# A change to a kernel

A Trainium2 kernel in raw Bass. Each change is traced through the code before it is run; then its result is given, and at the end why.

## The inputs

From the reference program:

~~~python
D_MODEL = 1024
BATCH = 1
SEQ = 256
DEPTH = 2
DEC_BATCH = 8
DEC_SEQ = 1
PAST_LEN = 2048
PAGE_SIZE = 128
GDN_HEADS = 4
GDN_DK = 128
GDN_DV = 128
GDN_CONV = 4
MLA_HEADS = 8
MLA_Q_LORA = 256
MLA_KV_LORA = 128
MLA_NOPE = 64
MLA_ROPE = 32
MLA_VDIM = 64
ROPE_BASE = 10000.0
ATTN_BLOCK = 128
ML_HEADS = 4
ML_DK = 64
ML_DV = 128
CHUNK = 64
D_FF = 2816
FFN_CONV = 3
NORM_EPS = 1e-6
GDN_QK = GDN_HEADS * GDN_DK
GDN_V = GDN_HEADS * GDN_DV
GDN_QKV = 2 * GDN_QK + GDN_V
MLA_QHEAD = MLA_NOPE + MLA_ROPE
MLA_V = MLA_HEADS * MLA_VDIM
MLA_SCALE = MLA_QHEAD ** -0.5
ML_QK = ML_HEADS * ML_DK
ML_V = ML_HEADS * ML_DV
ML_QKV = 2 * ML_QK + ML_V
IN_SIZES = (GDN_QKV, GDN_HEADS, GDN_HEADS, GDN_V, MLA_Q_LORA, MLA_KV_LORA, MLA_ROPE, ML_QKV, ML_HEADS, ML_HEADS, ML_V, 3 * D_MODEL)
IN_WIDTH = sum(IN_SIZES)
kernel_name = 'hybrid_gdn_mla_mlstm_convffn_step'
~~~

The reference program's inputs, by name, type and shape:

~~~text
x_prompt: float32 [1, 256, 1024]
x_sample: float32 [8, 1, 1024]
cache_kv_latent: float32 [2, 160, 128, 128]
cache_k_rope: float32 [2, 160, 128, 32]
state_gdn_conv: float32 [2, 8, 3, 1536]
state_gdn_S: float32 [2, 8, 4, 128, 128]
state_mlstm_C: float32 [2, 8, 4, 64, 128]
state_mlstm_n: float32 [2, 8, 4, 64]
state_mlstm_m: float32 [2, 8, 4]
state_ffn_conv: float32 [2, 8, 2, 2816]
page_table: int32 [8, 16]
norm1_g: float32 [2, 1024]
w_in: float32 [2, 1024, 7088]
gdn_conv_w: float32 [2, 4, 1536]
gdn_A_log: float32 [2, 4]
gdn_dt_bias: float32 [2, 4]
gdn_norm_g: float32 [2, 128]
mla_q_norm_g: float32 [2, 256]
mla_w_uq: float32 [2, 256, 768]
mla_kv_norm_g: float32 [2, 128]
mla_w_uk: float32 [2, 128, 512]
mla_w_uv: float32 [2, 128, 512]
ml_b_i: float32 [2, 4]
ml_b_f: float32 [2, 4]
ml_norm_g: float32 [2, 128]
w_branch_a: float32 [2, 512, 1024]
w_branch_b: float32 [2, 512, 1024]
w_branch_c: float32 [2, 512, 1024]
w_out: float32 [2, 1024, 1024]
norm2_g: float32 [2, 1024]
ffn_w_up: float32 [2, 1024, 5632]
ffn_conv_w: float32 [2, 3, 2816]
ffn_conv_b: float32 [2, 2816]
ffn_w_down: float32 [2, 2816, 1024]
final_norm_g: float32 [1024]
~~~

## The kernel

This version passes the check below. Parts that the changes do not touch are left out, as marked.

~~~python
from contextlib import ExitStack
import numpy as np
import concourse.bass as bass
from concourse import mybir
F32 = mybir.dt.float32
I32 = mybir.dt.int32
U32 = mybir.dt.uint32
ALU = mybir.AluOpType
ACT = mybir.ActivationFunctionType
AX_X = mybir.AxisListType.X
P = 128
D, KT = 1024, 8
L = 2
TP, NB = 256, 8
TT = TP + NB
# ... lines 16 to 18 left out
FFC = 22
# ... lines 20 to 23 left out
EPS = 1e-6
# ... lines 25 to 28 left out
SLOTS = 8
N_IN = 33
UNITS = N_IN + 24 + 12 + 8 + 2 * FFC + FFC
C_ID, C_ONE, C_INC, C_LVL = 0, 128, 256, 384
# ... lines 33 to 36 left out
SB = 19
Q_N1, Q_N2, Q_CW = 0, 8, 16
Q_GN, Q_QN, Q_KN, Q_MN = 64, 65, 67, 68
Q_FW, Q_FB, Q_NF = 69, 135, 157
Q_ROW = 165
N_PAR = 169
# ... lines 43 to 61 left out
LAST_PIECE = [k + 1 == len(PIECES) or PIECES[k + 1] != e for k, e in enumerate(PIECES)]
# ... lines 63 to 67 left out
def schedule():
    s, piece = [], [0]
    def add(name, n=1, reader="A", first=0):
        s.extend((name, i, reader) for i in range(first, first + n))
    def half(n):
        for _ in range(n):
            name, i, _, reader = PIECES[piece[0]]
            if LAST_PIECE[piece[0]]:
                s.append((name, i, reader))
            piece[0] += 1
# ... lines 78 to 84 left out
    for j in LAST_LEVELS:
# ... lines 86 to 91 left out
            add("kvT"); add("vvT", 1, "V")
# ... lines 93 to 99 stand in the diff
    s.extend(("bcN", i, "V") for i in (2, 3, 4, 5, 1, 0)); half(2)
    add("mkvT"); add("mvvT", 1, "V"); half(2)
# ... lines 102 to 130 left out
def turn_banks():
    first_page = {("ltr", 0): ("ss", 0), ("ltr", 16): ("ss", 1)}
    early = {e[0] for e in EARLY}
    bank_of, before, user, turn, held, mixed = {}, {}, {}, {8: -1, 6: -1, 2: -1}, set(), False
    for name, i, _ in SCHED:
        mixed = name == "l2" or mixed and name != "wb"
        for e in ([first_page[name, i]] if (name, i) in first_page else []) + [(name, i)]:
# ... lines 138 to 141 left out
            first, n = (0, 8) if not mixed else (6, 2) if name in early else (0, 6)
# ... lines 143 to 151 left out
SIGNALS = dict(
    branch_c=8, c_decayed=1, c_loaded=32, conv=12, conv_state=1, conv_tanh=12, decay_exp=1,
    decay_masked=1, diag_set=3, ffn_conv=22, ffn_sconv=2, ffn_stanh=2, ffn_tail=22, ffn_tanh=22, ffn_zeros=1, fh_loaded=16,
    hidden=2, hidden_norm=16, norm_raw=16, norm_square=16, norm_sum=14, hist_loaded=16, key_copied=2, key_turned=8, **{f"lat_in{n}": 32 for n in range(8)},
# ... lines 156 to 162 stand in the diff
    st_kr=16, st_m=16, st_pc=32, st_ps=16, st_sc=128, st_sn=32, st_sa=64, st_sb=64, scores_packed=2, solve_clear=1, v_diag=1, z_tanh=4,
# ... lines 164 to 166 left out
        self.arena, self.at, self.end = arena, at, end
# ... lines 168 to 175 left out
def build(nc, a):
    with ExitStack() as ctx:
        arena = ctx.enter_context(nc.sbuf_tensor("arena", [P, ARENA], F32))
        idx_raw = ctx.enter_context(nc.sbuf_tensor("idx_raw", [P, NB], I32))
        page_row = ctx.enter_context(nc.sbuf_tensor("page_row", [P, NB], U32))
        banks = ctx.enter_context(nc.psum_tensor("banks", [P, 8, 512], F32))
        fix = Region(arena, 0, ARENA)
        x = fix.take3(KT, TT)
        hn = fix.take3(KT, TT)
        ring = fix.take(SLOTS * 1024)
        const = fix.take(N_CONST)
        par = fix.take(N_PAR)
        same_wide = fix.take(152)
        prow = fix.take(4)
        pick, eighth = fix.take(40), fix.take(8)
# ... lines 191 to 210 left out
        ident = const[:, C_ID:C_ID + 128]
        ones = const[:, C_ONE:C_ONE + 128]
# ... lines 213 to 229 left out
        S = r.take3(NS, 128)
# ... lines 231 to 233 left out
        vd = scr[:, 0:1024].rearrange("p (n v) -> p n v", n=8)
        kvt = scr[:, 1024:1152]
# ... lines 236 to 244 left out
        raw, rms, nsum = l2sq, arena[:, a0 + 8 * TT:a0 + 9 * TT], arena[:, a0 + 9 * TT:a0 + 10 * TT]
        nsquare = arena[:, a0 + 10 * TT:a0 + 12 * TT].rearrange("p (k n) -> p k n", k=2)
# ... lines 247 to 253 left out
        cols = r.take(48)
# ... lines 255 to 260 left out
        kwpad, mvpad = r.take3(2, 32), r.take3(2, 32)
# ... lines 262 to 282 left out
        ckn, cqn = ckv, cq
# ... lines 284 to 290 stand in the diff
        ctxs = r.take3(8, 8)
# ... lines 292 to 312 left out
        krt, pp = r.take3(2, 512), r.take(512)
# ... lines 314 to 323 left out
        ends.append(r.at)
        assert max(ends) <= ARENA
        def sem(name):
            return ctx.enter_context(nc.semaphore(name))
        w_landed = [sem(f"w_landed{i}") for i in range(SLOTS)]
# ... lines 329 to 338 stand in the diff
        const_in, masks_in, idx_ready = sem("const_in"), sem("masks_in"), sem("idx_ready")
        x_in = [sem(f"x_in{i}") for i in range(4)]
        first_rows = sem("first_rows")
        blocks_set, picks_set, picks_zero = sem("blocks_set"), sem("picks_set"), sem("picks_zero")
# ... lines 343 to 348 stand in the diff
        given = {n: 0 for n in SIGNALS}
        NOUT = len(SCHED)
        def at(l, name, k):
            return signal[name], l * SIGNALS[name] + k
        def up(name, n=1):
            given[name] += n
            return signal[name], n
        def out(l, name, i=0):
            return out_ready, l * NOUT + WHERE[name, i] + 1
# ... lines 358 to 361 left out
        def read(name, i=0):
            reader, k = RANK[name, i]
            assert reads[reader] == k, (name, i, READS[reader][reads[reader]])
            reads[reader] += 1
# ... lines 366 to 371 stand in the diff
        def heads(ap, n):
# ... lines 373 to 386 left out
        def _(sp):
            units = a["weights"]
# ... lines 389 to 409 stand in the diff
                order, tile = [0], [0]
                def open_bank(name, i, *operands):
                    last = {}
                    for group in (BEFORE[name, i],) * (BEFORE[name, i] is not None) + operands:
# ... lines 414 to 428 left out
                def weights(dst, rhs, k, start=True, stop=True, needs=()):
                    for j in range(k):
                        if j < len(needs) and needs[j]:
# ... lines 432 to 438 stand in the diff
                                              start=(start and j == 0), stop=(stop and j == k - 1))
                        if part == 0:
                            assert j < k - 1
                            mm.then_inc(w_started, 1)
                        tile[0] += 1
                    return mm
                def key_weights(b, rhs, start, stop):
                    for j in range(4):
                        unit, part = divmod(l * UNITS * 8 + tile[0], 8)
                        slot = unit % SLOTS
                        if part == 0:
                            pe.wait_ge(w_landed[slot], landed[unit])
                        at_ = slot * 1024 + part * 128
# ... lines 452 to 454 left out
                        if part == 0:
                            mm.then_inc(w_started, 1)
# ... lines 457 to 462 left out
                def plain():
                    pe.sem_inc(spare["pe"], 1)
                piece, early = [0], [None]
                def half(n):
                    for _ in range(n):
                        k = piece[0]
                        name, i, parts, _ = PIECES[k]
                        first = k == 0 or LAST_PIECE[k - 1]
                        if (name, i) == ("wa", 0):
                            pe.wait_ge(*evac(l, "bcN", 5))
                        if (name, i) == ("wc", 0):
                            pe.wait_ge(*evac(l, "bcK", 3))
                        if first:
                            early[0] = open_bank(name, i)
                        rhs = oa if name == "wa" else oc if name == "wc" else hn if first else hn[:, 4:8, :]
                        if (name, i) == ("pa", 1):
                            mm = key_weights(early[0], rhs, first, LAST_PIECE[k])
                        else:
                            mm = weights(early[0][:, 0:TT], rhs, 4, first, LAST_PIECE[k])
                        if LAST_PIECE[k]:
                            in_order(name, i)
                            mm.then_inc(out_ready, 1)
                        piece[0] += 1
                def total(name, k):
# ... lines 487 to 520 left out
                def spread(name, h, row, first=0, last=TT):
# ... lines 522 to 677 left out
                for c_ in range(NCH):
                    b = claim("mqk", c_)
                    for h in range(NH):
                        mm = nc.tensor.matmul(b[:, h * P:(h + 1) * P], mk[:, h // 2, c_ * P:(c_ + 1) * P],
                                              mq[:, h, c_ * P:(c_ + 1) * P], start=True, stop=True)
# ... lines 683 to 689 stand in the diff
                    mm = nc.tensor.matmul(b[:, h * P:(h + 1) * P], vt[:, h, 0:P], pt[:, h, :], start=True, stop=True)
                mm.then_inc(out_ready, 1)
                b = claim("mc1", 0, ("mkT", 1))
# ... lines 693 to 698 left out
                def outer(j):
                    part, h = divmod(j, 4)
# ... lines 701 to 732 left out
                for i in (2, 3, 4, 5, 1, 0):
                    b = claim("bcN", i)
                    s, r_ = (32 * (i - 2), 0) if i >= 2 else (32 * (1 - i), 1)
                    nc.tensor.matmul(b[:, 0:TT], ident[s:s + 2, s + r_:s + r_ + 1].to_broadcast((2, P)), nrow[s:s + 2],
                                     start=True, stop=True).then_inc(out_ready, 1)
                half(2)
# ... lines 739 to 754 stand in the diff
                for n in range(NB):
                    for h in range(NH):
                        mm = nc.tensor.matmul(b[32 * h:32 * h + 32, 0:P], windows[:, h, 32 * n:32 * n + 32], C[:, 8 * (h // 2) + n, :],
                                              start=(n == 0), stop=(n == NB - 1), skip_group_check=True)
# ... lines 759 to 819 left out
                def values(g):
# ... lines 821 to 828 left out
                    for i in (2 * g, 2 * g + 1):
                        b = claim("pv", i, ("ptT", 3 * g + 2), ("uv", 1))
                        part = [slice(64 * j, 64 * j + 64) for j in range(2)]
# ... lines 832 to 836 left out
                        for j in range(2):
                            mm = nc.tensor.matmul(b[part[j], P:TP], v[j][1], ptt[:, 6 * i + 3 * j + 2, :], start=False, stop=True,
                                                  skip_group_check=True)
# ... lines 840 to 859 left out
                def pages(n):
                    g, s_ = divmod(n, 4)
                    pe.wait_ge(*at(l, f"lat_in{n}", 32))
                    if s_ == 0:
                        sb = open_bank("ss", g)
                    else:
                        sb = bank("ss", g)
                    for i in range(4):
                        b = claim("ltr", 4 * n + i)
                        for q in range(4):
                            r_ = 4 * i + q
                            mm = nc.tensor.transpose(b[:, q * P:(q + 1) * P], lat[n][:, r_ * P:(r_ + 1) * P], ident)
                        mm.then_inc(out_ready, 1)
                    half(1)
                    pe.wait_ge(*evac(l, "ltr", 4 * n + 2))
                    pe.wait_ge(*evac(l, "ltr", 4 * n + 3))
                    pe.wait_ge(*at(l, "key_turned", n + 1))
# ... lines 877 to 885 stand in the diff
                    else:
                        mm.then_inc(*up("page_scored"))
                def top(g):
                    pe.wait_ge(*at(l, "page_max", g + 1))
                    b = claim("mxT", g)
                    plain()
                    nc.tensor.transpose(b[0:1, 0:P], rmax[:, g:g + 1], ident).then_inc(out_ready, 1)
# ... lines 893 to 896 left out
                def turned(g):
                    if g:
                        half(1)
                    pe.wait_ge(*at(l, "page_sums", g + 1))
# ... lines 901 to 903 left out
                def context(g):
                    pe.wait_ge(*at(l, "powers_turned", g + 1))
# ... lines 906 to 944 left out
                for h in range(MH):
                    t, s_ = divmod(h, 2)
# ... lines 947 to 953 left out
                project("fg", 0, raw, needs=each("norm_raw", 8))
                total("n2", 14)
                project("fu", 0, raw)
                for j in range(1, FFC):
                    project("fg", j, hn, needs=each("hidden_norm", 8) if j == 1 else ())
                    project("fu", j, hn)
# ... lines 960 to 967 stand in the diff
            def preload():
                A(warm, ones[0:1, 0:1], ACT.Sqrt, scale=1.0 / D, bias=EPS)
            def load_par(l):
# ... lines 971 to 977 stand in the diff
                if k % 2 == 0:
                    act.wait_ge(x_in[k // 2], 16)
# ... lines 980 to 982 left out
            for l in range(L):
                reads["A"] = 0
                link, close = stepper(act, "act", l)
                def copy(dst, src, scale=1.0):
                    return A(dst, src, ACT.Copy, scale=scale)
                piece = [0]
                def half(n):
                    for _ in range(n):
                        name, i, _, reader = PIECES[piece[0]]
                        piece[0] += 1
                        if not LAST_PIECE[piece[0] - 1] or reader == "V":
                            continue
                        b = bank(name, i)
                        act.wait_ge(*out(l, name, i))
                        if name == "pm" and i < 2:
                            copy(mq[0:64, 2 * i, :], b[0:64, 0:TT])
                            last = copy(mq[64:128, 2 * i + 1, :], b[64:128, 0:TT])
                        elif name == "pm" and i < 4:
                            last = copy(mk[:, i - 2, :], b[:, 0:TT], 0.125)
                        elif name == "pm" and i < 8:
                            last = copy(mv[:, i - 4, :], b[:, 0:TT])
                        elif name == "pm":
                            last = A(mo[:, i - 8, :], b[:, 0:TT], ACT.Tanh, scale=0.5)
                        elif name == "pa" and i == 0:
                            last = copy(ckv, b[:, 0:TT])
                        elif name == "pa":
                            last = copy(cq[:, i - 2, :], b[:, 0:TT])
                        elif name == "ga":
                            last = A(mg[:, i, :], b[:, 0:TT], ACT.Tanh, scale=0.5)
                        else:
                            if name == "gb":
                                act.wait_ge(*at(l, "branch_c", i + 1))
                            last = A(gx[:, i, :], b[:, 0:TT], ACT.Tanh, scale=0.5)
                        last.then_inc(*read(name, i))
# ... lines 1017 to 1023 stand in the diff
                        copy(ci[:, j, 27:27 + TT], bank("pq", j)[:, 0:TT]).then_inc(*read("pq", j))
                    if j >= 2:
# ... lines 1026 to 1030 left out
                        A(thr[:, (j - 2) % 3, 0:TP], cvr[:, (j - 2) % 3, 0:TP], ACT.Tanh, scale=0.5).then_inc(*up("conv_tanh"))
                    if j == 2:
                        act.wait_ge(*out(l, "pG", BETA))
                        A(rows[:, R_B, :], bank("pG", BETA)[:, 0:TT], ACT.Tanh, scale=0.5).then_inc(*read("pG", BETA))
                    if j == 3:
                        act.wait_ge(*evac(l, "pG", FORGET))
                        link(A(rt[:, 2:4, :], rt[:, 0:2, :], ACT.Abs))
                        A(rt[:, 2:4, :], rt[:, 2:4, :], ACT.Exp, scale=-1.0).then_inc(*up("row_e"))
                        A(ea, prow[:, 0:1], ACT.Exp).then_inc(*up("row_ea"))
# ... lines 1040 to 1124 left out
                for c_ in range(NCH):
                    act.wait_ge(*out(l, "mkT", c_))
                    for h in range(NH):
                        k = (c_ * 6 + 5) * 4 + h
                        last = copy(kw[:, 4 * c_ + h, :], bank("mkT", c_)[:, h * 64:(h + 1) * 64], cols[:, k:k + 1])
                    last.then_inc(*read("mkT", c_))
                for c_ in range(NCH):
                    act.wait_ge(*out(l, "mvT", c_))
# ... lines 1133 to 1139 stand in the diff
                pair = bank("mc1")[:, 0:258].rearrange("p (t n) -> p t n", t=2)
                copy(c1, pair).then_inc(*read("mc1"))
                half(2)
                act.wait_ge(*evac(l, "os"))
# ... lines 1144 to 1150 left out
                A(nrow, bank("na")[:, 0:TT], ACT.Sqrt, scale=n_scale, bias=n_bias).then_inc(*read("na"))
                half(1)
                act.wait_ge(*out(l, "mn1"))
                copy(oc[:, :, P:TP], heads(bank("mn1"), P)).then_inc(*read("mn1"))
# ... lines 1155 to 1161 stand in the diff
                act.wait_ge(*out(l, "md"))
# ... lines 1163 to 1170 left out
                A(crow, crow, ACT.Sqrt, scale=1.0 / P, bias=1e-36).then_inc(*up("oc_root"))
# ... lines 1172 to 1174 left out
                for h in range(MH):
                    act.wait_ge(*out(l, "uq", h))
                    copy(qf[0:64, h, :], bank("uq", h)[0:64, 0:TT]).then_inc(*up("q_nope"))
# ... lines 1178 to 1263 left out
                for j in range(FFC):
# ... lines 1265 to 1274 left out
                    A(fth[:, j % 3, :], fcv[:, j % 3, :], ACT.Tanh, scale=0.5).then_inc(*up("ffn_tanh"))
                    if j in (SB, FFC - 1):
                        part = slice(0, SB) if j == SB else slice(SB, FFC)
                        act.wait_ge(*at(l, "ffn_sconv", 1 if j == SB else 2))
                        A(fts[:, part], fcs[:, part], ACT.Tanh, scale=0.5).then_inc(*up("ffn_stanh"))
# ... lines 1280 to 1282 left out
                    load_par(l + 1)
# ... lines 1284 to 1297 stand in the diff
                    dve.wait_ge(*square_of(k + 1))
                    if k > 1:
                        dve.wait_ge(*sum_of(k - 1))
                    tt_(nsum, nsum, nsquare[:, k % 2, :], ALU.add).then_inc(*sum_of(None))
            def norm_tile(m, k, first):
                norm_part(k, lambda c: up("norm_square") if c is None else at(m, "norm_square", first + c),
# ... lines 1304 to 1312 left out
            V.memset(n_bias, 4 * EPS).then_inc(picks_zero, 1)
# ... lines 1314 to 1318 left out
            for s, scale in ((0, 1.0 / P), (32, 1.0 / 256)):
                V.memset(n_scale[s:s + 2], scale)
                last = V.memset(n_bias[s:s + 2], EPS)
            last.then_inc(picks_zero, 1)
            dve.wait_ge(picks_zero, 2)
            for s in (0, 32):
# ... lines 1325 to 1331 stand in the diff
                    dve.wait_ge(*at(0, "norm_sum", k - 1))
                tt_(nsum, qkv[:, k, :], qkv[:, 0, :] if k == 1 else nsum, ALU.add).then_inc(*up("norm_sum"))
            for k in range(KT):
                if k % 2 == 0:
                    dve.wait_ge(x_in[k // 2], 16)
                ts(raw[:, k, :], x[:, k, :], par[:, Q_N1 + k:Q_N1 + k + 1], None, ALU.mult).then_inc(*up("norm_raw"))
# ... lines 1338 to 1352 left out
            for l in range(L):
                reads["V"] = 0
                link, close = stepper(dve, "dve", l)
                def normalise(name):
                    dve.wait_ge(*evac(l, name))
                    link(V.reciprocal(rms, rms))
                    for k in range(KT):
                        tt_(hn[:, k, :], raw[:, k, :], rms, ALU.mult).then_inc(*up("hidden_norm"))
# ... lines 1361 to 1365 left out
                V.tensor_copy(pack.rearrange("p k (q c) -> p k q c", q=4),
                              ring[:, 1024 * slot_:1024 * slot_ + 1024].rearrange("p (k q c) -> p k q c", k=KT, q=4)[:, :, :, 0:8]).then_inc(*up("packed"))
                normalise("n1")
                for j in range(2):
                    dve.wait_ge(*out(l, "pq", j))
                    tt_(ci[:, j, 27:27 + TT], bank("pq", j)[:, 0:TT], rms, ALU.mult).then_inc(*read("pq", j))
# ... lines 1372 to 1377 stand in the diff
                        if q == ALPHA:
                            ts(rt[:, 0, :], b, prow[:, 1:2], None, ALU.add).then_inc(*read("pG", q))
                        elif q == FORGET:
                            ts(rt[:, 1, :], b, prow[:, 3:4], -1.0, ALU.add, ALU.mult).then_inc(*read("pG", q))
                        else:
                            ts(rows[:, R_W, :], b, prow[:, 2:3], None, ALU.add).then_inc(*read("pG", q))
                def rows_u():
                    dve.wait_ge(*at(l, "row_e", 1))
                    e, u, d = rt[:, 2:4, :], rt[:, 4:6, :], rt[:, 6:8, :]
                    ts(u, e, 1.0, None, ALU.add).then_inc(*up("row_u"))
# ... lines 1388 to 1475 left out
                def unit(i):
# ... lines 1477 to 1516 left out
                def half(n):
                    for _ in range(n):
                        name, i, _, reader = PIECES[piece[0]]
                        piece[0] += 1
                        if LAST_PIECE[piece[0] - 1] and reader == "V":
                            if name == "pa":
                                early_pa(i)
                            elif name == "wa":
                                early_wa(i)
                            else:
                                early_wc(i)
# ... lines 1528 to 1636 left out
                tt_(mprod.rearrange("p (t s) n -> p t s n", s=2), mq_pairs[:, :, :, TP:TT],
                    mn.unsqueeze(2).to_broadcast((P, 2, 2, NB)), ALU.mult).then_inc(*up("msample_kv"))
                dve.wait_ge(*out(l, "sk"))
                stt(vnew, bank("sk")[:, 0:P], vrow_beta, vrow, ALU.mult, ALU.subtract).then_inc(*read("sk"))
                V.memset(vt[:, :, P:P + 1], 1.0).then_inc(*up("ones_column"))
                dve.wait_ge(*at(l, "mdecay_masked", 1))
                for c_ in range(NCH):
                    dve.wait_ge(*out(l, "mqk", c_))
                    tt_(pt[:, 4 * c_:4 * c_ + 4, :], dm[:, 4 * c_:4 * c_ + 4, :], heads(bank("mqk", c_), P), ALU.mult).then_inc(*read("mqk", c_))
                dve.wait_ge(*evac(l, "sk"))
                tt_(vd, vnew.unsqueeze(1).to_broadcast((P, NB, P)), eighth.unsqueeze(2).to_broadcast((P, NB, P)), ALU.mult).then_inc(*up("v_diag"))
                dve.wait_ge(*out(l, "os"))
# ... lines 1649 to 1655 stand in the diff
                    s = slot(j)
# ... lines 1657 to 1660 left out
                stt(oa, oa, par[:, Q_GN:Q_GN + 1], z, ALU.mult, ALU.mult).then_inc(*up("oa_scaled"))
                dve.wait_ge(*evac(l, "na"))
                V.reciprocal(nrow, nrow).then_inc(*up("na_root"))
# ... lines 1664 to 1678 left out
                stt(ckn, ckv, par[:, Q_KN:Q_KN + 1], bank("bcN", 1)[:, 0:TT], ALU.mult, ALU.mult).then_inc(*read("bcN", 1))
                dve.wait_ge(*out(l, "bcN", 0))
                for k in range(2):
                    last = stt(cqn[:, k, :], cq[:, k, :], par[:, Q_QN + k:Q_QN + k + 1], bank("bcN", 0)[:, 0:TT], ALU.mult, ALU.mult)
                last.then_inc(*read("bcN", 0))
# ... lines 1684 to 1690 stand in the diff
                half(2)
                dve.wait_ge(*at(l, "c_decayed", 1))
                for j in range(4):
                    dve.wait_ge(*out(l, "mout", j))
                    part, t = divmod(j, 2)
                    s = slice(8 * t + 4 * part, 8 * t + 4 * part + 4)
# ... lines 1697 to 1701 left out
                stt(oc, mo, 1.0, oc, ALU.add, ALU.mult).then_inc(*up("oc_raw"))
# ... lines 1703 to 1711 left out
                V.reciprocal(crow, crow).then_inc(*up("oc_inverse"))
                half(1)
                dve.wait_ge(*at(l, "st_ps", 16))
                V.memset(arena[:, ql_at:ql_at + 256], 0.0).then_inc(*up("query_zeros"))
                link(V.memset(arena[:, qr_at:qr_at + 1024], 0.0))
                for h in range(MH):
                    b = bank("uq", h)
                    dve.wait_ge(*out(l, "uq", h))
                    dve.wait_ge(*at(l, "q_nope", h + 1))
                    tt_(qf[64:128, h, :], b[64:128, 0:TT], rope[64:128, :], ALU.mult).then_inc(*read("uq", h))
                for i in range(4):
                    dve.wait_ge(*out(l, "bcK", i))
                    stt(oc[:, i, :], oc[:, i, :], par[:, Q_MN:Q_MN + 1], bank("bcK", i)[:, 0:TT], ALU.mult, ALU.mult).then_inc(*read("bcK", i))
# ... lines 1725 to 1727 left out
                link(tt_(q_sum, q_sin, qf[64:96, :, TP:TT], ALU.add))
# ... lines 1729 to 1736 stand in the diff
                    for h in range(4 * g, 4 * g + 4):
# ... lines 1738 to 1740 left out
                    s = slice(4 * g, 4 * g + 4)
                    V.tensor_reduce(mx[:, 0, s], ss[:, s, 0:P], AX_X, ALU.max)
                    link(V.tensor_reduce(mx[:, 1, s], ss[:, s, P:3 * P], AX_X, ALU.max))
                    ts(nmx[:, :, s], mx[:, :, s], -SCALE, None, ALU.mult).then_inc(*up("neg_max"))
                def divided(g):
                    dve.wait_ge(*at(l, "probs_raw", g + 1))
# ... lines 1747 to 1749 left out
                    tt_(ss[:, s, P:3 * P], ss[:, s, P:3 * P], smm[:, 1, s].unsqueeze(2).to_broadcast((P, 4, 2 * P)), ALU.mult).then_inc(*up("probs"))
# ... lines 1751 to 1754 left out
                for g in range(2):
                    s = slice(TP + 4 * g, TP + 4 * g + 4)
# ... lines 1757 to 1765 stand in the diff
                divided(0)
# ... lines 1767 to 1780 left out
                def pages(n):
# ... lines 1782 to 1784 left out
                    V.transpose(krt[:, n % 2, :], key[n]).then_inc(*up("key_turned"))
                    for i in (1, 3):
                        dve.wait_ge(*out(l, "ltr", 4 * n + i))
                        V.tensor_copy(ltt[:, n % 2, i, :], bank("ltr", 4 * n + i)).then_inc(*read("ltr", 4 * n + i))
# ... lines 1789 to 1806 left out
                def total(g):
# ... lines 1808 to 1872 left out
                for j in range(FFC):
# ... lines 1874 to 1890 left out
                    else:
                        link(tt_(hid[:, j, 0:TP], cv, bank("fu", j)[:, 0:TP], ALU.mult))
                        tt_(hid[:, j, 0:TP], hid[:, j, 0:TP], rms[:, 0:TP], ALU.mult)
                        tt_(us[:, j, :], bank("fu", j)[:, TP:TT], rms[:, TP:TT], ALU.mult).then_inc(*read("fu", j))
# ... lines 1895 to 1905 left out
                ts(page_row[:], page_row[:], float(NPOOL * 8), None, ALU.add).then_inc(*up("next_rows"))
                for n in range(8):
                    dve.wait_ge(*out(l, "fd", n))
# ... lines 1909 to 1925 stand in the diff
            tt_ = nc.gpsimd.tensor_tensor
            dma(const[:, 0:C_INC], a["const"][:, 0:C_INC]).then_inc(const_in, 16)
            dma(idx_raw[:], a["pages"]).then_inc(idx_ready, 16)
            def plain():
                pool.sem_inc(spare["pool"], 1)
# ... lines 1931 to 1933 left out
            def states(l):
# ... lines 1935 to 1937 left out
                for s, part in enumerate(halves):
                    dma(mn[part], row("n0", l).rearrange("p (t s n) -> p s t n", t=2, s=2)[:, s]).then_inc(*up("n_loaded", 16))
# ... lines 1940 to 1942 left out
            pool.wait_ge(x_in[3], 16)
# ... lines 1944 to 1951 left out
            for l in range(L):
# ... lines 1953 to 2030 left out
                for j in range(4):
# ... lines 2032 to 2034 left out
                    for s, part in enumerate(halves):
                        dma(row("sc_o", l).rearrange("p (t s n) -> p s t n", t=2, s=2)[:, s, t, 512 * k:512 * k + 512],
                            C[part, 8 * t + 4 * k:8 * t + 4 * k + 4, :].rearrange("p n v -> p (n v)")).then_inc(*up("st_sc", 16))
                pool.wait_ge(*evac(l, "md"))
                pool.wait_ge(*at(l, "st_ps", 16))
                for s in (64, 96):
                    nc.gpsimd.tensor_copy(kf[s:s + 32, :, 0:TP], kr[64:96, 0:TP].unsqueeze(1).to_broadcast((32, MH, TP))).then_inc(*up("key_copied"))
                    pool.wait_ge(*at(l, "key_copied", 1 + (s == 96)))
                def gather(n):
                    rows_ = bass.IndirectOffsetOnAxis(page_row[:, n:n + 1], 0)
                    nc.gpsimd.indirect_dma_start(lat[n], None, a["lat"], rows_).then_inc(*up(f"lat_in{n}", 16))
                    nc.gpsimd.indirect_dma_start(key[n], None, a["key"], rows_).then_inc(*up(f"lat_in{n}", 16))
# ... lines 2047 to 2050 left out
                for n in range(2):
                    gather(n)
                pool.wait_ge(*evac(l, "bcK", 3))
                pool.wait_ge(*at(l, "st_sc", 128))
                plain()
                for n in range(2, 4):
# ... lines 2057 to 2063 stand in the diff
                plain()
                dma(fs[:, :, 0:16], a["ffn0"][l].rearrange("p (j n) -> p j n", j=FFC)).then_inc(*up("fh_loaded", 16))
                for j in range(FFC):
                    pool.wait_ge(*evac(l, "fg", j))
                    plain()
# ... lines 2069 to 2079 left out
                if l + 1 < L:
                    plain()
                    states(l + 1)
                    pool.wait_ge(*out(l, "fd", 7))
                    pool.wait_ge(*at(l, "next_rows", 1))
# ... lines 2085 to 2090 stand in the diff
    return w.reshape(k // P, P, n // P, P).transpose(2, 1, 0, 3)
# ... lines 2092 to 2100 left out
    before = [small, qkv, zz]
# ... lines 2102 to 2108 left out
    up = tiles(w_up)
# ... lines 2110 to 2134 left out
def kernel(**inputs):
# ... lines 2136 to 2146 left out
    par = np.zeros((L, P, N_PAR), f32)
# ... lines 2148 to 2210 left out
~~~

## The check

Each version is built for the chip and then run in the instruction-level simulator with its race detector on. The run must end, and the outputs must be finite and agree with the reference within bounds. A version can fail by a data race, a semaphore race, a deadlock, NaN or inf, wrong values, a read of memory that it has not written, or a refusal by the build. The simulator fills memory that was never written with NaN and refuses most reads of bytes that still belong to an earlier tile.

## Change 1, to the kernel above

~~~diff
--- before.py
+++ after.py
@@ -93,7 +93,7 @@
         half(1)
     add("vn0"); half(1); add("s1"); add("o0"); add("ks", 1, "V"); half(1); add("vn1"); half(1); add("o1"); add("s2", 1, "V")
     add("bcM", 4, "V"); half(1); add("bcI", 4, "V"); half(1)
-    add("mkT", 2); add("mvT", 2); add("sk", 1, "V"); add("mqk", 2, "V"); add("os", 1, "V"); half(1)
+    add("mkT", 2); add("mvT", 2); add("sk", 1, "V"); add("mqk", 2, "V"); add("os", 1, "V"); half(2)
     add("mn0"); add("mc1"); half(2)
     add("out", 4, "V"); half(1); add("na"); add("out", 4, "V", 4); half(1)
     add("mn1"); add("mc2", 1, "V"); half(3)
@@ -156,7 +156,7 @@
     inverse=1, inverse_turned=1, m_loaded=64, mdecay_exp=1, mdecay_in=4, mdecay_masked=1, merged=8, mla_q=16, mla_kv=16,
     msample_kv=1, mv_diag=1, n_loaded=32, neg_max=2, new_products=1, next_rows=1,
     oa_scaled=1, oa_squares=1, oc_raw=1, oc_root=1, oc_inverse=1, oc_squares=1, ones_column=1, pads_zero=2,
-    page_max=2, powers_turned=2, page_scored=6, ctx_added=2, page_sums=2, par_loaded=80, packed=1, probs=2, probs_raw=2, qk_squares=1, q_nope=8, query_zeros=1,
+    page_max=2, powers_turned=2, page_scored=6, ctx_added=2, page_sums=2, par_loaded=16, prow_loaded=64, packed=1, probs=2, probs_raw=2, qk_squares=1, q_nope=8, query_zeros=1,
     l2_root=1, na_root=1, query_blocks=1, row_e=1, row_ea=1,
     row_ln=1, row_m=1, row_m0=1, row_u=1, rows_act=1, rows_dve=1, s_decayed=8, s_loaded=16,
     sample_pads=1, window_zero=1, sconv=1, sconv_tanh=1, silu=13, st_ckv=16, st_conv=16, st_ffn=16,
@@ -284,7 +284,7 @@
         r = Region(arena, g0, s_at)
         qr_at = r.at
         r.take(1056)
-        qr_pad = arena[:, qr_at:qr_at + 1024].rearrange("p (i g s m) -> p i g s m", i=4, g=2, s=4)
+        qr_pad = arena[:, qr_at:qr_at + 1024].rearrange("p (g s m) -> p g s m", g=2, s=4)
         ckb = r.take3(2, P)[0:32]
         snew, pnew, pnr = r.take(2)[0:32], r.take(2)[0:32], r.take(2)[0:32]
         rmax, negm, psum, rsum = r.take(2), r.take(2), r.take(2), r.take(2)
@@ -329,10 +329,10 @@
         runs, landed, total = [], [], [0] * SLOTS
         for u in range(L * UNITS):
             i, j = STREAM[2 * (u % UNITS)], STREAM[2 * (u % UNITS) + 1]
-            runs.append([(i, 0, 2)] if i % 2 == 0 and j == i + 1 else [(i, 0, 1), (j, 1, 1)])
-            total[u % SLOTS] += 16 * len(runs[-1])
+            runs.append([(i, 0, 2)] if u and i % 2 == 0 and j == i + 1 else [(i, 0, 1), (j, 1, 1)])
+            total[u % SLOTS] += 16 * len(runs[-1]) if u else 16
             landed.append(total[u % SLOTS])
-        w_started = sem("w_started")
+        w_started, first_half = sem("w_started"), sem("first_half")
         out_ready = sem("out_ready")
         read_by = {"A": sem("read_by_scalar"), "V": sem("read_by_vector")}
         own = {e: sem(f"own_{e}") for e in ("act", "dve", "pool")}
@@ -343,6 +343,8 @@
         layer_open = sem("layer_open")
         spare = {e: sem(f"spare_{e}") for e in ("pe", "pool")}
         last_square, last_root, last_norm, y_out = sem("last_square"), sem("last_root"), sem("last_norm"), sem("y_out")
+        last_inverse, last_spread, last_copy, last_scaled, last_pool = (
+            sem(f"last_{n}") for n in ("inverse", "spread", "copy", "scaled", "pool"))
         rows_clear = sem("rows_clear")
         last_sum, last_total = sem("last_sum"), sem("last_total")
         signal = {n: sem(n) for n in SIGNALS}
@@ -366,6 +368,8 @@
             return read_by[reader], 1
         def bank(name, i=0):
             return banks[:, BANK_OF[name, i], :]
+        roots, totals = cols[:, 0:3], bank("fd", 0)[:, 0:3]
+        last_rms = [bank("fd", i)[:, 0:TT] for i in (1, 2)]
         def slot(j):
             k = 8 * (j % 4) + 4 * (j // 4)
             return slice(k, k + 4)
@@ -389,21 +393,24 @@
             def load_x(i):
                 sp.dma_start(x[:, 2 * i:2 * i + 2, :].rearrange("p k n -> p (k n)"), a["x"][:, 2 * TT * i:2 * TT * (i + 1)]).then_inc(x_in[i], 16)
             sp.dma_start(par, a["par"][0]).then_inc(*up("par_loaded", 16))
-            load_x(0)
             for u in range(L * UNITS):
                 slot = (u % SLOTS) * 1024
                 if u == 1:
-                    for i in range(1, 4):
+                    for i in range(2, 4):
                         load_x(i)
                 if u >= SLOTS:
                     sp.wait_ge(w_started, u - SLOTS + 2)
                 for h, at_, n in runs[u]:
+                    if u == 0 and at_ == 0:
+                        sp.dma_start(ring[:, 0:512], units[h // 2][:, 512 * (h % 2):512 * (h % 2) + 512]).then_inc(first_half, 16)
+                        load_x(1)
+                        continue
                     sp.dma_start(ring[:, slot + 512 * at_:slot + 512 * (at_ + n)],
                                  units[u // UNITS * UNITS + h // 2][:, 512 * (h % 2):512 * (h % 2 + n)]).then_inc(w_landed[u % SLOTS], 16)
-            for i in range(4):
-                sp.wait_ge(last_norm, 2 * i + 3)
-                sp.dma_start(a["y"][:, 2 * TT * i:2 * TT * (i + 1)], hn[:, 2 * i:2 * i + 2, :].rearrange("p k n -> p (k n)")).then_inc(y_out, 16)
-            sp.wait_ge(y_out, 64)
+            for k, n in ((0, 2), (2, 2), (4, 1)):
+                sp.wait_ge(last_norm, k + n)
+                sp.dma_start(a["y"][:, TT * k:TT * (k + n)], hn[:, k:k + n, :].rearrange("p k n -> p (k n)")).then_inc(y_out, 16)
+            sp.wait_ge(y_out, 80)
         @block.tensor
         def _(pe):
             for l in range(L):
@@ -432,7 +439,9 @@
                             pe.wait_ge(*needs[j])
                         unit, part = divmod(l * UNITS * 8 + tile[0], 8)
                         slot = unit % SLOTS
-                        if part == 0:
+                        if unit == 0 and part == 0:
+                            pe.wait_ge(first_half, 16)
+                        elif part == 0 or unit == 0 and part == 4:
                             pe.wait_ge(w_landed[slot], landed[unit])
                         at_ = slot * 1024 + part * 128
                         mm = nc.tensor.matmul(dst, ring[:, at_:at_ + 128], rhs[:, j, :],
@@ -683,7 +692,7 @@
                     mm.then_inc(out_ready, 1)
                 b = claim("os", 0, ("sk", 0))
                 nc.tensor.matmul(heads(b[:, 0:NS], NB), vnew, vsel, start=True, stop=True).then_inc(out_ready, 1)
-                half(1)
+                half(2)
                 pe.wait_ge(*at(l, "ones_column", 1))
                 b = claim("mn0", 0, ("mqk", 0), ("mvT", 1))
                 for h in range(NH):
@@ -739,16 +748,20 @@
                 pe.wait_ge(*at(l, "msample_kv", 1))
                 b = claim("mkvT")
                 plain()
-                nc.tensor.transpose(b[0:64, 0:P], kwpad.rearrange("p t n -> p (t n)"), ident).then_inc(out_ready, 1)
+                nc.tensor.transpose(b[0:64, 0:P], kwpad.rearrange("p t n -> p (t n)"), ident)
+                nc.tensor.matmul(b[64:128, 0:P], kwpad.rearrange("p t n -> p (t n)"), ident, start=True, stop=True,
+                                 skip_group_check=True).then_inc(out_ready, 1)
                 b = claim("mvvT")
                 plain()
-                nc.tensor.transpose(b[0:64, 0:P], mvpad.rearrange("p t n -> p (t n)"), ident).then_inc(out_ready, 1)
+                nc.tensor.transpose(b[0:64, 0:P], mvpad.rearrange("p t n -> p (t n)"), ident)
+                nc.tensor.matmul(b[64:128, 0:P], mvpad.rearrange("p t n -> p (t n)"), ident, start=True, stop=True,
+                                 skip_group_check=True).then_inc(out_ready, 1)
                 half(2)
                 pe.wait_ge(*at(l, "mv_diag", 1))
                 for j in range(4):
                     part, t = divmod(j, 2)
                     b = claim("mout", j, ("mkvT", 0))
-                    nc.tensor.matmul(b, kvt[32 * t:32 * t + 32, :], vd[32 * t:32 * t + 32, 4 * part:4 * part + 4, :].rearrange("p n v -> p (n v)"),
+                    nc.tensor.matmul(b, kvt[32 * j:32 * j + 32, :], vd[32 * j:32 * j + 32, 4 * part:4 * part + 4, :].rearrange("p n v -> p (n v)"),
                                      start=True, stop=True).then_inc(out_ready, 1)
                 half(1)
                 b = claim("mq", 0, ("mout", 3))
@@ -877,9 +890,7 @@
                     for i in range(4):
                         nc.tensor.matmul(heads(sb[32 * i:32 * i + 32, :], 32), ql_pad[:, g, s_, :], turned_lat(n)[:, :, 32 * i:32 * i + 32],
                                          start=(s_ == 0), stop=False, skip_group_check=True)
-                    for i in range(4):
-                        mm = nc.tensor.matmul(sb[32 * i:32 * i + 32, :], qr_pad[:, i, g, s_, :], krt[:, n % 2, :],
-                                              start=False, stop=(s_ == 3), skip_group_check=True)
+                    mm = nc.tensor.matmul(sb, qr_pad[:, g, s_, :], krt[:, n % 2, :], start=False, stop=(s_ == 3), skip_group_check=True)
                     if s_ == 3:
                         in_order("ss", g)
                         mm.then_inc(out_ready, 1)
@@ -960,8 +971,20 @@
                 for n in range(8):
                     project("fd", n, hid, FFC, needs=[] if n else [at(l, "hidden", 1)] + [None] * (SB - 1) + [at(l, "hidden", 2)])
                 assert order[0] == NOUT and tile[0] == UNITS * 8 and piece[0] == len(PIECES)
-            pe.wait_ge(last_sum, 7)
-            nc.tensor.matmul(banks[:, 0, 0:TT], ones, nsum, start=True, stop=True).then_inc(last_total, 1)
+            tokens = [slice(0, P), slice(P, TP), slice(TT - P, TT)]
+            pe.wait_ge(last_sum, 6)
+            for i, s in enumerate(tokens):
+                nc.tensor.matmul(totals[:, i:i + 1], nsum[:, s], ones[:, 0:1], start=(i == 0), stop=False, skip_group_check=True)
+            pe.wait_ge(last_square, KT)
+            for i, s in enumerate(tokens):
+                mm = nc.tensor.matmul(totals[:, i:i + 1], nsquare[:, 1, s], ones[:, 0:1], start=False, stop=True, skip_group_check=True)
+            mm.then_inc(last_total, 1)
+            pe.wait_ge(last_inverse, 1)
+            for b in last_rms:
+                for i, s in enumerate(tokens[:2]):
+                    nc.tensor.matmul(b[:, s], roots[:, i:i + 1].to_broadcast((P, P)), ident, start=True, stop=True, skip_group_check=True)
+                nc.tensor.matmul(b[:, TP:TT], roots[96:128, 2:3].to_broadcast((32, P)), ident[96:128, P - NB:P],
+                                 start=True, stop=True, skip_group_check=True).then_inc(last_spread, 1)
         @block.scalar
         def _(act):
             A = nc.scalar.activation
@@ -971,7 +994,8 @@
                 if l:
                     nc.scalar.dma_start(par, a["par"][l]).then_inc(*up("par_loaded", 16))
                 for s in range(0, P, 32):
-                    nc.scalar.dma_start(prow[s:s + 4, :], a["par"][l][0:4, Q_ROW:Q_ROW + 4]).then_inc(*up("par_loaded", 16))
+                    nc.scalar.dma_start(prow[s:s + 4, :], a["par"][l][0:4, Q_ROW:Q_ROW + 4]).then_inc(*up("prow_loaded", 16))
+            nc.scalar.dma_start(x[:, 0:2, :].rearrange("p k n -> p (k n)"), a["x"][:, 0:2 * TT]).then_inc(x_in[0], 16)
             act.wait_ge(rows_clear, 1)
             load_par(0)
             for k in range(KT):
@@ -1017,7 +1041,7 @@
                 act.wait_ge(layer_open, l + 1)
                 act.wait_ge(*out(l, "n1"))
                 A(rms, bank("n1")[:, 0:TT], ACT.Sqrt, scale=1.0 / D, bias=EPS).then_inc(*read("n1"))
-                act.wait_ge(*at(l, "par_loaded", 80))
+                act.wait_ge(*at(l, "prow_loaded", 64))
                 for j in range(14):
                     if 2 <= j < 12:
                         act.wait_ge(*out(l, "pq", j))
@@ -1133,7 +1157,7 @@
                     copy(vt[:, 4 * c_:4 * c_ + 4, 0:P], heads(bank("mvT", c_), P)).then_inc(*read("mvT", c_))
                 act.wait_ge(*at(l, "mdecay_in", 4))
                 A(dm, dm, ACT.Exp, scale=-1.0).then_inc(*up("mdecay_exp"))
-                half(1)
+                half(2)
                 act.wait_ge(*out(l, "mn0"))
                 copy(oc[:, :, 0:P], heads(bank("mn0"), P)).then_inc(*read("mn0"))
                 act.wait_ge(*out(l, "mc1"))
@@ -1155,7 +1179,7 @@
                 half(5)
                 act.wait_ge(*out(l, "mkvT"))
                 act.wait_ge(*out(l, "out", 7))
-                copy(kvt[0:64, :], bank("mkvT")[0:64, 0:P]).then_inc(*read("mkvT"))
+                copy(kvt, bank("mkvT")[:, 0:P]).then_inc(*read("mkvT"))
                 half(3)
                 act.wait_ge(*out(l, "mq"))
                 copy(mrows, bank("mq")[:, 0:P]).then_inc(*read("mq"))
@@ -1284,14 +1308,23 @@
                 assert reads["A"] == len(READS["A"])
                 close()
             act.wait_ge(last_total, 1)
-            A(rms, banks[:, 0, 0:TT], ACT.Sqrt, scale=1.0 / D, bias=EPS).then_inc(last_root, 1)
+            A(roots, totals, ACT.Sqrt, scale=1.0 / D, bias=EPS).then_inc(last_root, 1)
+            act.wait_ge(last_spread, 2)
+            A(rms, last_rms[1], ACT.Copy).then_inc(last_copy, 1)
+            for k, n in ((5, 1), (6, 2)):
+                act.wait_ge(last_pool, k + n - 5)
+                nc.scalar.dma_start(a["y"][:, TT * k:TT * (k + n)], hn[:, k:k + n, :].rearrange("p k n -> p (k n)")).then_inc(y_out, 16)
         @block.vector
         def _(dve):
             V = nc.vector
             stt, tt_, ts = V.scalar_tensor_tensor, V.tensor_tensor, V.tensor_scalar
             def norm_part(k, square_of, sum_of, first=0):
                 V.tensor_tensor(nsquare[:, k % 2, :] if k else nsum, x[:, k, :], x[:, k, :], ALU.mult).then_inc(*square_of(None))
-                if first is not None:
+                if first is None:
+                    ts(raw[:, k, :], x[:, k, :], par[:, Q_NF + k:Q_NF + k + 1], None, ALU.mult).then_inc(last_scaled, 1)
+                    if k == KT - 1:
+                        return
+                else:
                     ts(raw[:, k, :], x[:, k, :], par[:, (Q_N2 if first else Q_N1) + k:(Q_N2 if first else Q_N1) + k + 1], None,
                        ALU.mult).then_inc(*up("norm_raw"))
                 if k:
@@ -1325,7 +1358,7 @@
                 V.memset(n_scale[s:s + 1], 4.0 / P)
                 last = V.memset(n_bias[s:s + 1], 4 * EPS)
             last.then_inc(picks_set, 1)
-            dve.wait_ge(*at(0, "par_loaded", 80))
+            dve.wait_ge(*at(0, "par_loaded", 16))
             def add_square(k):
                 dve.wait_ge(*at(0, "norm_square", k + 1))
                 if k > 1:
@@ -1372,6 +1405,7 @@
                 dve.wait_ge(*out(l, "pS"))
                 tt_(strips, bank("pS")[:, 0:TT], rms, ALU.mult).then_inc(*read("pS"))
                 def gates():
+                    dve.wait_ge(*at(l, "prow_loaded", 64))
                     for q in (ALPHA, FORGET, INPUT):
                         dve.wait_ge(*out(l, "pG", q))
                         b = bank("pG", q)[:, 0:TT]
@@ -1649,7 +1683,7 @@
                 V.tensor_copy(oa[:, :, TP:TT], heads(bank("os")[:, 0:NS], NB)).then_inc(*read("os"))
                 V.memset(windows[:, :, 8:240:33], 0.0)
                 V.tensor_copy(windows[:, :, 0:232:33], mq[:, :, TP:TT])
-                half(6)
+                half(7)
                 dve.wait_ge(*at(l, "s_decayed", 8))
                 def add_outer(j):
                     dve.wait_ge(*out(l, "out", j))
@@ -1684,7 +1718,7 @@
                 half(2)
                 dve.wait_ge(*out(l, "mvvT"))
                 dve.wait_ge(*out(l, "out", 7))
-                tt_(vd[0:64], bank("mvvT")[0:64, 0:P].unsqueeze(1).to_broadcast((64, NB, P)), eighth[0:64].unsqueeze(2).to_broadcast((64, NB, P)),
+                tt_(vd, bank("mvvT")[:, 0:P].unsqueeze(1).to_broadcast((P, NB, P)), eighth.unsqueeze(2).to_broadcast((P, NB, P)),
                     ALU.mult).then_inc(*up("mv_diag"))
                 dve.wait_ge(*at(l, "mv_diag", 1))
                 dve.sem_inc(*read("mvvT"))
@@ -1729,8 +1763,8 @@
                 V.tensor_copy(ckrep.rearrange("p (n h) -> p n h", h=8), ckn[:, TP:TT].unsqueeze(2).to_broadcast((P, 8, 8)))
                 for i in range(4):
                     for g in range(2):
-                        at_ = i * 256 + P * g
-                        last = V.tensor_copy(arena[32 * i:32 * i + 32, qr_at + at_:qr_at + at_ + 160].rearrange("p (s m) -> p s m", s=4)[:, :, 0:8],
+                        at_ = qr_at + 512 * g + 32 * i
+                        last = V.tensor_copy(arena[32 * i:32 * i + 32, at_:at_ + 544].rearrange("p (s m) -> p s m", s=4)[:, :, 0:8],
                                              q_sum[:, :, 4 * g:4 * g + 4].rearrange("p h s -> p s h"))
                 last.then_inc(*up("query_blocks"))
                 def masked(g):
@@ -1757,9 +1791,9 @@
                     tt_(lat_new[:, 32 * g:32 * g + 32].rearrange("p (s m) -> p s m", s=4),
                         arena[:, ql_at + P * g:ql_at + P * g + 160].rearrange("p (s m) -> p s m", s=4)[:, :, 0:8],
                         ckn[:, s].unsqueeze(2).to_broadcast((P, 4, 8)), ALU.mult)
-                    at_ = qr_at + 512 + P * g
+                    at_ = qr_at + 512 * g + 64
                     last = tt_(key_new[:, 32 * g:32 * g + 32].rearrange("p (s m) -> p s m", s=4),
-                               arena[64:96, at_:at_ + 160].rearrange("p (s m) -> p s m", s=4)[:, :, 0:8],
+                               arena[64:96, at_:at_ + 544].rearrange("p (s m) -> p s m", s=4)[:, :, 0:8],
                                kr[64:96, s].unsqueeze(2).to_broadcast((32, 4, 8)), ALU.mult)
                 last.then_inc(*up("new_products"))
                 half(2)
@@ -1909,17 +1943,17 @@
                     stt(x[:, n, :], bank("fd", n)[:, 0:TT], 0.5, x[:, n, :], ALU.mult, ALU.add).then_inc(*read("fd", n))
                     dve.wait_ge(*evac(l, "fd", n))
                     if l + 1 < L:
-                        dve.wait_ge(*at(l + 1, "par_loaded", 80))
+                        dve.wait_ge(*at(l + 1, "par_loaded", 16))
                         norm_tile(l + 1, n, 0)
                     else:
                         last_tile(n)
                 assert reads["V"] == len(READS["V"])
                 close()
             dve.wait_ge(last_root, 1)
-            V.reciprocal(rms, rms).then_inc(last_norm, 1)
-            dve.wait_ge(last_norm, 1)
-            for k in range(KT):
-                stt(hn[:, k, :], x[:, k, :], par[:, Q_NF + k:Q_NF + k + 1], rms, ALU.mult, ALU.mult).then_inc(last_norm, 1)
+            V.reciprocal(roots, roots).then_inc(last_inverse, 1)
+            dve.wait_ge(last_spread, 1)
+            for k in range(5):
+                tt_(hn[:, k, :], raw[:, k, :], last_rms[0], ALU.mult).then_inc(last_norm, 1)
         @block.gpsimd
         def _(pool):
             dma = nc.gpsimd.dma_start
@@ -2057,7 +2091,10 @@
                     gather(n)
                 pool.wait_ge(*evac(l, "pv", 3))
                 plain()
-                for n in range(4, NB):
+                gather(4)
+                for n in range(5, NB):
+                    pool.wait_ge(*out(l, "ltr", 4 * (n - 4) + 3))
+                    plain()
                     gather(n)
                 pool.wait_ge(*evac(l, "ov"))
                 pool.wait_ge(*at(l, "st_ckv", 16))
@@ -2085,6 +2122,10 @@
                     plain()
                     history(l + 1)
                 close()
+            pool.wait_ge(last_copy, 1)
+            pool.wait_ge(last_scaled, KT)
+            for k in range(5, KT):
+                tt_(hn[:, k, :], raw[:, k, :], rms, ALU.mult).then_inc(last_pool, 1)
         assert not [n for n in SIGNALS if given[n] != L * SIGNALS[n]], given
 def tiles(w):
     k, n = w.shape
~~~

### Trace

1. The hunks in order.
   - `SCHED`, PE, ACT: `half(1)` becomes `half(2)` after `os`. DVE: `half(6)` becomes `half(7)`.
   - `SIGNALS`: `par_loaded` 16, new `prow_loaded` 64, with the waits split.
   - `qr_pad`: `(i g s m)` becomes `(g s m)`. Query writes, `key_new` and the page score matmul follow.
   - Weight unit 0 lands in two halves on `first_half` and `w_landed[0]`. `x` tiles 0-1 load from ACT, the next pair at u=0, the rest at u=1.
   - `mkvT`/`mvvT` fill partitions 64-127 too. `kvt`, `vd` and `mout` use four strips.
   - Final norm: `totals` in `fd` 0's bank, `roots` in `cols`, `last_rms` in the banks of `fd` 1 and 2. DVE and Pool share the scaling, with five new semaphores.
   - Pool: gathers 5-7 wait on `ltr` outputs.

2. Unit 0. `runs[0]` is always `[(i,0,1),(j,1,1)]`. `total[0]` becomes 16, so `landed[0]=16`. The `at_ == 0` run increments `first_half` by 16; the other increments `w_landed[0]` by 16. PE waits on `first_half` at part 0 and on `w_landed[0]` at part 4, where columns 512-1023 begin. Unit 8 (slot 0) adds 16 or 32 onto 16, matching its DMAs. Does the DVE `pack` copy read unit 0 with no `first_half` wait? `slot_` is left out, but it supplies the small projections. DVE consumes `pq` 0 and 1 before `pS`, and `read` asserts that order, so `pS` is behind them in the schedule. That places the small unit after unit 0, as far as the print shows.

3. `x`. `x_in[0]` gets 16 from ACT. `load_x(1)` runs at u=0; 2 and 3 run at u=1. Each has its own semaphore, so partial DMA counts cannot mix. The ACT DMA precedes the `rows_clear` wait and depends on nothing.

4. Parameters. Over two layers `given` is 32 for `par_loaded` and 4·16·2=128 for `prow_loaded`, matching the final assert. DVE waits 16 before `par`, then 64 in `gates()` before `prow`. ACT waits 64 before its first `prow` read. Has ACT lost its ordering against `par`? ACT first waits for `n1`; DVE waits for `par` before producing `norm_raw`, and PE's projections consume `norm_raw` before ACT's conv work. `layer_open` and the DVE outputs also sit in the chain. This closes for the printed accesses.

5. Query pads. A write goes to 512g + 32i + 136s + h, which in `(g s m)` is page s, column 32i+8s+h. For g=0, i=0, s=0 that is 0; for g=0, i=2, s=1 it is 200 (page 1, column 72). The last is 512+96+408+7=1023. The intermediate slice reaches 1152, past the 1024 of the pad, but `[:, :, 0:8]` touches nothing beyond 1023. The memset covers all 1024. Each column block 32i is nonzero only on partitions 32i to 32i+31, so the single [128,128] stationary is block diagonal and equals the four old matmuls. `start=False` follows latent matmuls that opened all four quadrants when s_=0. `key_new` reads partitions 64-95 at offset 64, which is i=2. Correct.

6. Duplicated strips. The plain matmul gives `kwpad.T @ ident`, 64 rows at output partition 64, a legal column tile. Its `start=True` clears quadrants 2 and 3 only, per the Trainium skill's PSUM page, so the transpose in quadrants 0 and 1 stands. j=2 reads rows 64-95 (t=0) and j=3 reads rows 96-127 (t=1), matching `divmod(j,2)`. Does overwriting `vd[64:128]` and `kvt[64:128]` hit live data? Both writers wait for `out` 7, the last outer product. The `mkvT` evacuation and `mv_diag` precede `mout`. Does `eighth` repeat on the upper 64 rows? Its fill is left out; the earlier `v_diag` uses all 128 rows, so they are written, but the pattern cannot be checked. Four row tiles could collide in one bank, but each `mout` claims its own bank entry.

7. Final sums. k=1..6 give six `last_sum` increments, and k=7 returns before the add. `last_square` reaches 8. PE adds `nsquare[:, 1]`, which is 7%2=1. In `totals`, i=0 has `start=True`; columns 1 and 2 meet cleared bits and overwrite; the second three add. Token slices are 0-127, 128-255 and 136-263, so tokens 256-263 sit on partitions 120-127 of column 2. `last_sum` at 6 puts the `fd` 0 read behind PE.

8. Spread. `out[p,t] = sum_k roots[k]·ident[k,t] = roots[t]`. The third matmul uses rows 96-127 and `ident` columns 120-127, landing on tokens 256-263. Repeated `start=True` clears bits, not data, and nothing accumulates there. The `fd` 1 and 2 reads finished before `last_square` reached 8. DVE waits `last_spread` 1 and reads the first bank; ACT waits 2 and reads the second, while PE writes only the second after the first increment. Pool works from the SBUF copy `rms`, so no PSUM operand reaches GpSimd.

9. Final stores. `raw` 0-4 were written before square 7, whose increment is in the chain to `last_root`; Pool waits `last_scaled` 8 for 5-7. SP waits 2, 4, 5; ACT waits `last_pool` 1, 3. Five DMAs give 80, the final wait. `roots` in `cols` could alias `raw` or `rms`; the bases are left out. FFN operands are finished by then through PE order.

10. Gathers. n=5 waits for `ltr` 7 (page 1), n=7 for `ltr` 15 (page 3). Pages 1-3 were gathered earlier, so Pool does not wait on a page that its own blocked gather supplies. No cycle is seen.

11. The extra half. Schedule, PE and ACT each put two pieces between `os` and `mn0`; DVE moves from 6 to 7 before `out` 0. The reader orders agree. Yet PE asserts `piece[0] == len(PIECES)` and no printed call drops by one. Would the total overrun? With only fixed counts, `PIECES[piece[0]]` would raise during the build. Lines 102-130 and the matching tails, as well as `PIECES`, are left out, so whether a tail takes the remainder cannot be decided. The shift must also keep `wa` 0 behind `bcN` 5; where `wa` 0 falls is not printed.

12. Weighing. No printed line yields a certain fault. The first possible failure is the piece total at build, then `wa` 0 placement, then `cols` aliasing. The riskiest new access is PE writing rms values into `fd` 1 and 2's banks, closed by `pe.wait_ge(last_square, KT)` and `last_inverse`. The forecast is a pass, with the unseen piece count as the main doubt.

Verdict before the run: it passes the check (chance of passing: 72 in 100).

### Result

The version passed the check. It also gave the right result on a Trainium2 chip.

## Why change 1 passed

A near version failed with a data race:

~~~text
PsumBankConflict: PSUM bank conflict (core 0): Activation READ(banks) and the earlier DVE READ(banks) both use PSUM bank 1, partitions 0-31, and nothing orders them: the earlier instruction is DVE instruction #1376 and engine Activation is only synchronized with DVE instructions through #1371.
Prior Instruction I-9824 : DVE TensorTensor out=[dt.float32@arena_set+3168:[[53180, 128], [1, 264]]] in=[dt.float32@arena_set+40526:[[53180, 128], [1, 264]], dt.float32@banks_set+512:[[4096, 128], [1, 264]]] op=AluOpType.mult  update:S[last_norm]++1
[cut]
~~~

From that version to this one:

~~~diff
--- before.py
+++ after.py
@@ -369,5 +369,6 @@
         def bank(name, i=0):
             return banks[:, BANK_OF[name, i], :]
-        roots, totals, last_rms = cols[:, 0:3], bank("fd", 0)[:, 0:3], bank("fd", 1)[:, 0:TT]
+        roots, totals = cols[:, 0:3], bank("fd", 0)[:, 0:3]
+        last_rms = [bank("fd", i)[:, 0:TT] for i in (1, 2)]
         def slot(j):
             k = 8 * (j % 4) + 4 * (j // 4)
@@ -974,5 +975,5 @@
             pe.wait_ge(last_sum, 6)
             for i, s in enumerate(tokens):
-                nc.tensor.matmul(totals[:, i:i + 1], nsum[:, s], ones[:, 0:1], start=True, stop=False, skip_group_check=True)
+                nc.tensor.matmul(totals[:, i:i + 1], nsum[:, s], ones[:, 0:1], start=(i == 0), stop=False, skip_group_check=True)
             pe.wait_ge(last_square, KT)
             for i, s in enumerate(tokens):
@@ -980,8 +981,9 @@
             mm.then_inc(last_total, 1)
             pe.wait_ge(last_inverse, 1)
-            for i, s in enumerate(tokens[:2]):
-                nc.tensor.matmul(last_rms[:, s], roots[:, i:i + 1].to_broadcast((P, P)), ident, start=True, stop=True, skip_group_check=True)
-            nc.tensor.matmul(last_rms[:, TP:TT], roots[96:128, 2:3].to_broadcast((32, P)), ident[96:128, P - NB:P],
-                             start=True, stop=True, skip_group_check=True).then_inc(last_spread, 1)
+            for b in last_rms:
+                for i, s in enumerate(tokens[:2]):
+                    nc.tensor.matmul(b[:, s], roots[:, i:i + 1].to_broadcast((P, P)), ident, start=True, stop=True, skip_group_check=True)
+                nc.tensor.matmul(b[:, TP:TT], roots[96:128, 2:3].to_broadcast((32, P)), ident[96:128, P - NB:P],
+                                 start=True, stop=True, skip_group_check=True).then_inc(last_spread, 1)
         @block.scalar
         def _(act):
@@ -1308,6 +1310,6 @@
             act.wait_ge(last_total, 1)
             A(roots, totals, ACT.Sqrt, scale=1.0 / D, bias=EPS).then_inc(last_root, 1)
-            act.wait_ge(last_spread, 1)
-            A(rms, last_rms, ACT.Copy).then_inc(last_copy, 1)
+            act.wait_ge(last_spread, 2)
+            A(rms, last_rms[1], ACT.Copy).then_inc(last_copy, 1)
             for k, n in ((5, 1), (6, 2)):
                 act.wait_ge(last_pool, k + n - 5)
@@ -1952,5 +1954,5 @@
             dve.wait_ge(last_spread, 1)
             for k in range(5):
-                tt_(hn[:, k, :], raw[:, k, :], last_rms, ALU.mult).then_inc(last_norm, 1)
+                tt_(hn[:, k, :], raw[:, k, :], last_rms[0], ALU.mult).then_inc(last_norm, 1)
         @block.gpsimd
         def _(pool):
~~~

The tightest place is the final norm, where the 1/rms row must reach both DVE and ACT out of PSUM. DVE multiplies tiles 0-4 straight from `last_rms[0]`, while ACT copies the same values to `rms` for Pool, with no wait between the two readers. This holds because `last_rms = [bank("fd", i)[:, 0:TT] for i in (1, 2)]` gives each reader its own bank. PE fills the first and increments `last_spread`, then fills the second. DVE waits for 1, ACT for 2, so PE is writing only the second bank once DVE may read the first.

The near version had one `last_rms` in the bank of `fd` 1, and both engines waited for `last_spread` 1. The message names that pair: the Activation READ and the DVE TensorTensor that updates `last_norm`, both in bank 1, partitions 0-31, "nothing orders them". The deciding rule is in the message and in the Trainium skill's PSUM page: two engines may not use one bank and quadrant at once, reads against reads included.

The near version also had `start=True` on all three `totals` columns. By that page each clears the bits of the whole bank and quadrants, so the later `start=False` matmuls would overwrite columns 0 and 1 rather than add. `start=(i == 0)` prevents this. The message does not show it; not run separately.

The trace in hindsight. The forecast was right. Step 8 decided it: DVE reads the first bank, ACT the second. Step 7 closed the bit clearing.

Step 6 is not false but incomplete in "Four row tiles could collide in one bank, but each `mout` claims its own bank entry". Entries are assigned to physical banks in `turn_banks`, so separate entries alone do not prove separate banks; the deciding lines of that assignment are left out, and the pass fits it.

Step 12 names the PE writes as riskiest; the two unordered PSUM readers were the riskier access.

Steps 2, 4, 6, 9 and 11 rested partly on left-out lines. The pass settles the piece total at build, the place of `wa` 0, the repeat in `eighth` and the aliasing of `cols` for the tested inputs.

To carry over. When a change lets two engines read one PSUM result with no wait between them, check that each reads its own bank, and that no matmul still writes the bank being read.
